# A change to a kernel

A Trainium2 kernel in raw Bass. Each change is traced through the code before it is run; then its result is given, and at the end why.

## The inputs

From the reference program:

~~~python
D_MODEL = 1024
BATCH = 1
SEQ = 512
DEPTH = 1
D_MIX = D_MODEL
N_MIXERS = 4
GROUP_W = D_MIX // N_MIXERS
HEAD_DIM = 64
N_HEADS_G = GROUP_W // HEAD_DIM
SSD_STATE = 128
SSD_CONV = 4
SSD_CHUNK = 128
RWKV_DECAY_LORA = 32
RWKV_A_LORA = 32
RWKV_GATE_LORA = 64
RWKV_GN_EPS = 64e-5
GLA_DK = GROUP_W // 2
GLA_HEAD_K = GLA_DK // N_HEADS_G
GLA_GATE_LORA = 16
GLA_GATE_TAU = 16.0
GLA_CHUNK = 64
MLSTM_CONV = 4
MLSTM_CHUNK = 64
N_EXPERTS = 32
TOP_K = 4
D_EXPERT = D_MODEL
SWIGLU_LIMIT = 7.0
SWIGLU_ALPHA = 1.702
EXPERT_BLOCK = 128
PLE_DIM = 256
DEEPNORM_ALPHA = (2 * DEPTH) ** 0.25
DEEPNORM_BETA = (8 * DEPTH) ** -0.25
LN_EPS = 1e-5
NORM_EPS = 1e-5
SSD_SPLITS = (GROUP_W, GROUP_W, SSD_STATE, SSD_STATE, N_HEADS_G)
RWKV_SPLITS = (GROUP_W, GROUP_W, GROUP_W, RWKV_DECAY_LORA, RWKV_A_LORA, RWKV_GATE_LORA)
GLA_SPLITS = (GLA_DK, GLA_DK, GROUP_W, GLA_GATE_LORA, GROUP_W)
MLSTM_SPLITS = (GROUP_W, GROUP_W, GROUP_W, N_HEADS_G, N_HEADS_G, GROUP_W)
DEPTH_2 = 2
def setup_inputs(seed=0):
    out = dict(first_inputs(seed))
    for name, value in second_inputs(seed + 1).items():
        if name != "x":
            out[name + "_2"] = value
    return out
def setup_inputs(seed=0):
    import zlib
    import numpy as np
    out = dict(_drawn_inputs(seed))
    spreads = {}
    factors = {'mlstm_i_b': 8.0,
     'da_lambda_2': 3.295,
     'da_norm_g_2': 21.443,
     'hg_lb_fwd_2': 8.0,
     'hg_lb_bwd_2': 8.0,
     'hg_norm_g_2': 29.585,
     'conv_b_2': 6.618,
     'mem_2': 3.163,
     'w_mem_kv_2': 3.192}
    for name, (base, spread) in spreads.items():
        noise = np.random.default_rng([zlib.crc32(name.encode()), seed]).standard_normal(out[name].shape)
        drawn = base * np.exp(spread * noise) if base else spread * noise
        out[name] = __import__('jax').numpy.asarray(drawn.astype(out[name].dtype))
    for name, factor in factors.items():
        out[name] = (out[name] * factor).astype(out[name].dtype)
    return out
~~~

## The kernel

This version passes the check below. Parts that the changes do not touch are left out, as marked.

~~~python
from contextlib import ExitStack, contextmanager
import numpy as np
import concourse.bass as bass
from concourse import mybir
F32 = mybir.dt.float32
I32 = mybir.dt.int32
F32R = mybir.dt.float32r
ALU = mybir.AluOpType
ACT = mybir.ActivationFunctionType
AX = mybir.AxisListType
P = 128
S = 512
# ... lines 13 to 138 left out
def stage(nc, *names):
    with ExitStack() as ctx:
        sems = [ctx.enter_context(nc.semaphore(n)) for n in names]
# ... lines 142 to 146 left out
def lasting(nc, *names):
    with ExitStack() as ctx:
        sems = [ctx.enter_context(nc.semaphore(n)) for n in names]
# ... lines 150 to 164 left out
class Kit:
# ... lines 166 to 179 left out
    def keep_busy(self, out, *widths):
        for n in widths:
            self.nc.tensor.matmul(out[:, 0:n], self.c("ident"), self.c("fwd", P, 0, n), start=True, stop=True)
# ... lines 183 to 206 left out
def project(K, w, n_tiles, kt, high, low, n, out, residual=None, alpha=1.0, ring=4):
# ... lines 208 to 283 left out
def parts_of(K, x, n=S):
# ... lines 285 to 289 left out
NORM_SEMS = ["x_mean", "x_centred", "x_squared", "x_var", "x_root", "x_inverse", "x_spread", "x_scaled", "x_biased",
             "x_high", "x_low"]
EARLY_SEMS = ["e_summed", "e_shift", "e_prepared", "e_centred", "e_squared"]
class Early:
    def __init__(self, K, x, m, mu, var, sq, sems):
        self.K, self.x, self.m, self.mu, self.var, self.sq = K, x, m, mu, var, sq
        self.summed, self.shift, self.prepared, self.centred, self.squared = sems
    def add(self, dve, total, j, made):
        if 1 <= j < self.m:
            dve.wait_ge(made, j + 1)
            if j >= 2:
                dve.wait_ge(self.summed, j - 1)
            self.K.nc.vector.tensor_tensor(total, self.x[:, 0, :] if j == 1 else total, self.x[:, j, :], ALU.add).then_inc(self.summed, 1)
    def pe_shift(self, pe, total):
        pe.wait_ge(self.summed, self.m - 1)
        weight = self.K.c("mean768" if self.m == 6 else "mean896", P, 0, 1).to_broadcast([P, P])
        self.K.nc.tensor.matmul(self.mu, weight, total, start=True, stop=True).then_inc(self.shift, 1)
    def pe_start(self, pe):
        self.K.nc.tensor.matmul(self.var[:, 0:P], self.K.c("ones"), self.K.c("zeros"), start=True, stop=False)
    def pe_square(self, pe, j):
        pe.wait_ge(self.squared, j + 1)
        quarter_sums(self.K, self.var, self.sq(j))
    def pe_offset(self, pe, j):
        pe.wait_ge(self.centred, j + 1)
        self.K.nc.tensor.matmul(self.mu, self.K.c("mean1024"), self.x[:, j, :], start=(j == self.m), stop=(j == DT - 1))
    def dve_prepare(self, dve, j, alpha):
        dve.wait_ge(self.shift, 1)
        self.K.nc.vector.scalar_tensor_tensor(self.x[:, j, :], self.x[:, j, :], alpha, self.mu, ALU.mult, ALU.subtract).then_inc(self.prepared, 1)
    def dve_centre(self, dve, j):
        self.K.nc.vector.tensor_tensor(self.x[:, j, :], self.x[:, j, :], self.mu, ALU.subtract).then_inc(self.centred, 1)
    def dve_take(self, dve, j, made):
        dve.wait_ge(self.prepared, j - self.m + 1)
        self.K.nc.vector.tensor_tensor(self.x[:, j, :], self.x[:, j, :], made, ALU.add).then_inc(self.centred, 1)
    def act_warm(self, act, spot=None):
        self.K.nc.scalar.activation(self.sq(DT - 1)[:, 0:1] if spot is None else spot, self.K.c("eps", P, 0, 1), ACT.Sqrt)
    def act_square(self, act, j):
        act.wait_ge(self.centred, j + 1)
        self.K.nc.scalar.activation(self.sq(j), self.x[:, j, :], ACT.Square).then_inc(self.squared, 1)
def quarter_sums(K, out, sq, weight=None, stop=False):
    weight = K.c("mean1024", P, 0, 32) if weight is None else weight
    for c in range(NT):
        mm = K.nc.tensor.matmul(out[32 * c:32 * c + 32, 0:P], weight, sq[:, c * P:(c + 1) * P], start=False, stop=stop)
    return mm
class Norm:
    def __init__(self, K, x, gain, bias, mu, spare, sq, root, sems, idle, high=None, low=None):
        self.idle = idle
        self.K, self.x, self.gain, self.bias, self.mu, self.spare, self.sq = K, x, gain, bias, mu, spare, sq
        self.root, self.high, self.low = root, high, low
        (self.mean_ready, self.centred, self.squared, self.var_ready, self.root_ready, self.inverse, self.spread,
         self.scaled, self.biased, self.high_ready, self.low_ready) = sems
    def mean_part(self, j):
        return self.K.nc.tensor.matmul(self.mu, self.K.c("mean1024"), self.x[:, j, :], start=(j == 0), stop=(j == DT - 1))
    def mean_of_sum(self, pe, total, summed):
        pe.wait_ge(summed, DT - 2)
        self.K.nc.tensor.matmul(self.mu, self.K.c("mean1024"), total, start=True, stop=False)
    def add_to_sum(self, dve, total, j, made, summed):
        if 1 <= j < DT - 1:
            dve.wait_ge(made, j + 1)
            if j >= 2:
                dve.wait_ge(summed, j - 1)
            self.K.nc.vector.tensor_tensor(total, self.x[:, 0, :] if j == 1 else total, self.x[:, j, :], ALU.add).then_inc(summed, 1)
    def pe_means(self, pe):
        for j in range(DT):
            mm = self.mean_part(j)
        mm.then_inc(self.mean_ready, 1)
    def pe(self, pe, between=None):
        nc, K = self.K.nc, self.K
        nc.tensor.matmul(self.spare[:, 0:P], K.c("ones"), K.c("zeros"), start=True, stop=False)
        K.keep_busy(self.idle, 384)
        for j in range(DT):
            K.keep_busy(self.idle, 192)
            pe.wait_ge(self.squared, j + 1)
            for c in range(NT):
                mm = nc.tensor.matmul(self.spare[32 * c:32 * c + 32, 0:P], K.c("mean1024", P, 0, 32), self.sq(j)[:, c * P:(c + 1) * P],
                                      start=False, stop=(j == DT - 1))
        mm.then_inc(self.var_ready, 1)
        if between is not None:
            between()
        K.keep_busy(self.idle, 384, 384)
        self.pe_spread(pe)
# ... lines 370 to 376 stand in the diff
        self.pe_spread(pe)
        self.K.keep_busy(self.idle, 384, 384)
    def pe_quarter_mean(self, pe):
        self.K.keep_busy(self.idle, 512)
        pe.wait_ge(self.mean_ready, 1)
        for c in range(NT):
            row = self.K.c("ident")[:, 32 * c:32 * c + 1].to_broadcast([P, P])
            mm = self.K.nc.tensor.matmul(self.mu[:, c * P:(c + 1) * P], row, self.root, start=True, stop=True)
        mm.then_inc(self.mean_ready, 1)
    def act_quarter_mean(self, act):
        self.K.nc.scalar.activation(self.root, self.mu[:, 0:P], ACT.Copy).then_inc(self.mean_ready, 1)
    def pe_spread(self, pe):
        nc, K = self.K.nc, self.K
        pe.wait_ge(self.inverse, 1)
        for c in range(NT):
            row = K.c("ident")[:, 32 * c:32 * c + 1].to_broadcast([P, P])
            mm = nc.tensor.matmul(self.spare[:, c * P:(c + 1) * P], row, self.root, start=True, stop=True)
        mm.then_inc(self.spread, 1)
    def act_squares(self, act):
        nc = self.K.nc
        for j in range(DT):
            act.wait_ge(self.centred, j + 1)
            nc.scalar.activation(self.sq(j), self.x[:, j, :], ACT.Square).then_inc(self.squared, 1)
        self.act_root(act)
    def act_root(self, act):
        nc = self.K.nc
        act.wait_ge(self.var_ready, 1)
        nc.scalar.activation(self.root, self.spare[:, 0:P], ACT.Sqrt, bias=self.K.c("eps", P, 0, 1)).then_inc(self.root_ready, 1)
    def act_results(self, act):
        nc = self.K.nc
        for j in range(DT):
            act.wait_ge(self.scaled, j + 1)
            if self.high is None:
                nc.scalar.activation(self.x[:, j, :], self.x[:, j, :], ACT.Identity, bias=self.bias(j)).then_inc(self.biased, 1)
            else:
                nc.scalar.activation(self.high[:, j, :], self.x[:, j, :], ACT.Identity, bias=self.bias(j)).then_inc(self.high_ready, 1)
    def act_bias(self, act, j):
        act.wait_ge(self.low_ready, j + 1)
        self.K.nc.scalar.activation(self.x[:, j, :], self.x[:, j, :], ACT.Identity, bias=self.bias(j)).then_inc(self.biased, 1)
    def dve(self, dve, mean_made):
        nc, K, x = self.K.nc, self.K, self.x
        dve.wait_ge(self.mean_ready, 2 if mean_made else 1)
        for j in range(DT):
            nc.vector.tensor_tensor(x[:, j, :], x[:, j, :], self.mu, ALU.subtract).then_inc(self.centred, 1)
        dve.wait_ge(self.centred, DT)
        dve.wait_ge(self.root_ready, 1)
        nc.vector.reciprocal(self.root, self.root).then_inc(self.inverse, 1)
        self.dve_results(dve)
    def act_early(self, act, offset):
        self.K.nc.scalar.activation(offset, self.mu, ACT.Square).then_inc(self.mean_ready, 1)
        self.act_root(act)
    def dve_early(self, dve):
# ... lines 429 to 441 stand in the diff
        dve.wait_ge(self.spread, 1)
        def low_part(j):
            dve.wait_ge(self.high_ready, j + 1)
# ... lines 445 to 451 stand in the diff
            if self.high is not None and j >= 2:
                low_part(j - 2)
        if self.high is not None:
            low_part(DT - 2)
            low_part(DT - 1)
def last_norm(K, x, gain, bias, out):
    nc = K.nc
    with ExitStack() as ctx:
        sq = K.sb(ctx, "sq", [P, DT, S])
        root = K.sb(ctx, "root", [P, P])
        idle = K.ps(ctx, "idle", [P, S])
        with stage(nc, *NORM_SEMS, "stored") as (block, *sems):
            norm = Norm(K, x, gain, bias, K.mu[:, :], K.spare[:, :], lambda j: sq[:, j, :], root[:, :], sems[:-1], idle[:, :])
            stored = sems[-1]
            @block.sync
            def _(sp):
                for j in range(DT):
                    sp.wait_ge(norm.biased, j + 1)
                    sp.dma_start(out[:, j, :], x[:, j, :]).then_inc(stored, 16)
                sp.wait_ge(stored, 16 * DT)
            @block.tensor
            def _(pe):
                norm.pe_early(pe, K.last_square, sq[:, 0, :])
            @block.scalar
            def _(act):
                norm.act_early(act, sq[:, 0, :])
                norm.act_results(act)
            @block.vector
            def _(dve):
                norm.dve_early(dve)
def transposes(K, items):
    nc = K.nc
    with ExitStack() as ctx:
        bank = K.ps(ctx, "bank", [P, 4, NT, P])
        with stage(nc, "turned", "taken_v", "taken_a") as (block, turned, taken_v, taken_a):
            @block.tensor
            def _(pe):
                for n, (src, dst) in enumerate(items):
                    rows, wide = src.shape[0], src.shape[1] // P
                    if n >= 4:
                        pe.wait_ge(taken_a if n % 2 else taken_v, (n - 4) // 2 + 1)
                    for j in range(wide):
                        mm = nc.tensor.transpose(bank[:, n % 4, j, 0:rows], src[:, j * P:(j + 1) * P],
                                                 K.c("ident", rows, 0, rows))
                    mm.then_inc(turned, 1)
            @block.vector
            def _(dve):
                for n, (src, dst) in enumerate(items):
                    if n % 2 == 0:
                        dve.wait_ge(turned, n + 1)
                        nc.vector.tensor_copy(dst, bank[:, n % 4, 0:src.shape[1] // P, 0:src.shape[0]]).then_inc(taken_v, 1)
            @block.scalar
            def _(act):
                for n, (src, dst) in enumerate(items):
                    if n % 2 == 1:
                        act.wait_ge(turned, n + 1)
                        nc.scalar.activation(dst, bank[:, n % 4, 0:src.shape[1] // P, 0:src.shape[0]], ACT.Copy).then_inc(taken_a, 1)
MEM_TILES = 8
MEMORY_SEMS = ["mem_in", "mem_split_h", "mem_split_l", "kv_loaded0", "kv_loaded1", "kv_high", "kv_low", "kv_product", "kv_taken", "kv_stored0", "kv_stored1"]
class MemoryTiles:
    def __init__(self, K, a, mem, raw, wh, wl, out):
        self.nc, self.a, self.mem, self.raw, self.wh, self.wl, self.out = K.nc, a, mem, raw, wh, wl, out
        self.high, self.low, self.count = K.mem_parts[:, 0, :, :], K.mem_parts[:, 1, :, :], 2 * MEM_TILES
    def signals(self, sems):
        self.mem_in, self.split_h, self.split_l = sems[0:3]
        self.loaded, (self.w_high, self.w_low, self.product, self.taken), self.stored = sems[3:5], sems[5:9], sems[9:11]
    def sync_mem(self, sp):
        sp.dma_start(self.mem, self.a["mem_2"]).then_inc(self.mem_in, 16)
    def sync_load(self, sp, t):
        if t >= 2:
            sp.wait_ge(self.w_low, t - 1)
        sp.dma_start(self.raw[t % 2][:, :], self.a["w_mem_kv_2"][t // MEM_TILES][t % MEM_TILES]).then_inc(self.loaded[t % 2], 16)
    def sync_store(self, sp, t):
        sp.wait_ge(self.taken, t + 1)
        sp.dma_start(self.a["mem_kv"][t // MEM_TILES][:, t % MEM_TILES, :], self.out[:, t % 2, :]).then_inc(self.stored[t % 2], 16)
    def sync_end(self, sp):
        for r in (0, 1):
            sp.wait_ge(self.stored[r], 16 * (self.count // 2))
    def tensor(self, pe, t, half, bank):
        if half == 0:
# ... lines 532 to 1191 left out
        py, pz, pzt = ([G[:, 2 * f + i, :].rearrange("p (g t) -> p g t", t=64) for i in range(2)] for f in range(3))
# ... lines 1193 to 1792 left out
def arrival(K, a, x, y, gates, kept, saved, gain, bias):
    nc = K.nc
    with ExitStack() as ctx:
# ... lines 1796 to 1821 left out
        bank = K.ps(ctx, "bank", [P, 2, S])
# ... lines 1823 to 1829 left out
        with stage(nc, *names, *NORM_SEMS) as (block, *sems):
# ... lines 1831 to 1870 left out
            def _(pe):
# ... lines 1872 to 1896 left out
                K.keep_busy(bank[:, 0, :], 512, 512)
# ... lines 1898 to 1901 left out
                norm.mean_part(DT - 1).then_inc(norm.mean_ready, 1)
# ... lines 1903 to 1922 left out
                K.keep_busy(mu[:, :], 512, 512, 512, 512)
# ... lines 1924 to 2031 left out
def mixture(K, a, x, place_y, gates, kept, saved, gain, shift):
# ... lines 2033 to 2035 left out
    with ExitStack() as ctx:
# ... lines 2037 to 2095 left out
        before = y[:, 0, P:2 * P - EXPERTS].rearrange("p (j e) -> p j e", j=NT - 1)
# ... lines 2097 to 2102 left out
        with stage(nc, *[f"loaded{r}" for r in range(RAW)], *[f"more_loaded{r}" for r in range(2 * PARTS)], "pair_gates", "first_mask", "first_placed", "first_high", "picked", "rank_made", "ranks_ready", "order_made", "order_ready", "back_made", "back_ready", "late_mixed", "mask_ready", "placed", "few_ready", "number_ready", "g_high", "copied", "gates_turned",
# ... lines 2104 to 2241 left out
            def _(pe):
# ... lines 2243 to 2334 left out
                K.keep_busy(pd[:, 1, :], 512)
# ... lines 2336 to 2355 left out
                K.keep_busy(pd[:, 1, :], 512)
# ... lines 2357 to 2380 left out
                K.keep_busy(pu[:, 3, :], 512)
# ... lines 2382 to 2385 left out
                K.keep_busy(pu[:, 3, :], 512)
# ... lines 2387 to 2742 left out
class Embedding:
    def __init__(self, K, ctx, sems, a, x, gain, bias, acc, bank, mu, spare):
        self.K, self.nc, self.a, self.x, self.acc, self.bank = K, K.nc, a, x, acc, bank
# ... lines 2746 to 2778 left out
    def tensor(self, pe):
        K, nc, x, norm, acc, bank = self.K, self.nc, self.x, self.norm, self.acc, self.bank
# ... lines 2781 to 2793 left out
        def turn(k):
            if k:
                K.keep_busy(norm.spare, 256)
# ... lines 2797 to 2828 left out
        norm.mean_part(DT - 1).then_inc(norm.mean_ready, 1)
        norm.pe(pe)
        nc.tensor.matmul(K.mu[:, 0:P], K.c("ones"), K.c("zeros"), start=True, stop=False)
        for j in range(DT):
            K.keep_busy(norm.idle, 192)
# ... lines 2834 to 2939 left out
def mixers(K, a, layer, x, cs, sn, gain, bias):
# ... lines 2941 to 2943 left out
    with ExitStack() as ctx:
# ... lines 2945 to 2950 left out
        with ExitStack() as c1:
# ... lines 2952 to 3046 left out
            with stage(nc, *names) as (block, *sems):
# ... lines 3048 to 3095 left out
                def _(pe):
# ... lines 3097 to 3396 left out
                    for i in range(1, 6):
                        if i == 1:
                            K.keep_busy(X0, 512, 512, 512)
                        level(1, i)
                        if i == 5:
                            K.keep_busy(X0, 512, 512)
# ... lines 3403 to 4080 left out
def feed_forward(K, a, layer, x, gain, bias):
# ... lines 4082 to 4087 left out
    with ExitStack() as ctx:
# ... lines 4089 to 4104 left out
        with stage(nc, "loaded0", "loaded1", "loaded2", "high_ready", "low_ready", "product", "centre", "sides", "silu", "full", "done",
                   "done_low", "taken", *EARLY_SEMS, *NORM_SEMS) as (block, *sems):
            loaded = sems[:3]
            high_ready, low_ready, product, centre, sides, silu, full, done, done_low, taken = sems[3:13]
# ... lines 4109 to 4198 left out
            def _(act):
# ... lines 4200 to 4212 left out
                def middle(n, g):
                    act.wait_ge(product, 2 * n + g + 1)
                    o = n + FT * g
                    nc.scalar.activation(cv[:, g, :], ps[:, n % 2, g, :], ACT.Identity, bias=K.cols[:, bcol + o:bcol + o + 1],
                                         scale=K.cols[:, wcol + 2 * FT + o:wcol + 2 * FT + o + 1]).then_inc(centre, 1)
# ... lines 4218 to 4242 left out
            def _(dve):
# ... lines 4244 to 4249 left out
                def left(n, g):
                    dve.wait_ge(centre, 2 * n + g + 1)
# ... lines 4252 to 4291 left out
        K.last_square = sq[:, DT - 1, :]
        K.ahead = [(raw[:, i, 0:D], next_high[i]) for i in range(FIRST_TILES)]
# ... lines 4294 to 4297 left out
        K.spare = K.ps(ctx, "x_var", [P, S])
# ... lines 4299 to 4346 left out
        K = Kit(nc, const, cols)
        K.mem_parts = mem_parts
# ... lines 4349 to 4361 left out
~~~

## The check

Each version is built for the chip and then run in the instruction-level simulator with its race detector on. The run must end, and the outputs must be finite and agree with the reference within bounds. A version can fail by a data race, a semaphore race, a deadlock, NaN or inf, wrong values, a read of memory that it has not written, or a refusal by the build. The simulator fills memory that was never written with NaN and refuses most reads of bytes that still belong to an earlier tile.

## Change 1, to the kernel above

~~~diff
--- before.py
+++ after.py
@@ -370,7 +370,7 @@
         K.keep_busy(self.idle, 384, 384)
     def pe_early(self, pe, last, offset):
         quarter_sums(self.K, self.spare, last)
-        self.K.keep_busy(self.idle, 512)
+        self.K.keep_busy(self.idle, 192)
         pe.wait_ge(self.mean_ready, 1)
         quarter_sums(self.K, self.spare, offset, self.K.c("minus128", P, 0, 1).to_broadcast([P, 32]), True).then_inc(self.var_ready, 1)
         self.K.keep_busy(self.idle, 384, 384)
@@ -429,13 +429,12 @@
         nc, x = self.K.nc, self.x
         def centre(j):
             nc.vector.tensor_tensor(x[:, j, :], x[:, j, :], self.mu, ALU.subtract).then_inc(self.centred, 1)
-        dve.wait_ge(self.mean_ready, 1)
-        centre(0)
-        centre(1)
+        for j in range(3):
+            centre(j)
         dve.wait_ge(self.root_ready, 1)
         nc.vector.reciprocal(self.root, self.root).then_inc(self.inverse, 1)
-        centre(2)
         centre(3)
+        centre(4)
         self.dve_results(dve, centre)
     def dve_results(self, dve, centre=None):
         nc, x = self.K.nc, self.x
@@ -445,7 +444,7 @@
             nc.vector.scalar_tensor_tensor(self.low[:, j, :], x[:, j, :], self.bias(j), self.high[:, j, :], ALU.add, ALU.subtract).then_inc(self.low_ready, 1)
         for j in range(DT):
             if centre is not None:
-                if j in (2, 3, 4, 5):
+                if j in (3, 4, 5):
                     centre(j + 2)
                 dve.wait_ge(self.centred, j + 1)
             nc.vector.scalar_tensor_tensor(x[:, j, :], x[:, j, :], self.gain(j), self.spare, ALU.mult, ALU.mult).then_inc(self.scaled, 1)
~~~

### Trace

1. The hunks.
 - `pe_early`: `keep_busy(self.idle, 512)` becomes 192, which touches PSUM tile `idle` and constants `ident` and `fwd`.
 - `dve_early`, start: `dve.wait_ge(self.mean_ready, 1)` goes, and `centre(0..2)` now run first. They read `x[:, j, :]` and `mu` and write `x`, with `centred` +1 each.
 - `dve_early`, after the reciprocal: `centre(3)`, `centre(4)` replace `centre(2)`, `centre(3)`.
 - `dve_results`: the tuple becomes `(3, 4, 5)`, so the in-loop calls are `centre(5)`, `centre(6)`, `centre(7)`.

2. Filler width: is 192 legal? `keep_busy` issues `matmul(out[:, 0:n], ident, fwd[0:n], start=True, stop=True)`. Here n = 192 writes 768 bytes per partition of `idle`, inside one 2 KiB bank. `pe` already uses the same width with `self.idle`. Nothing printed in `last_norm` reads `idle`, and no semaphore hangs on it. Only time changes.

3. Coverage of the tiles, with DT = 8. Before: 0, 1, then 2, 3, then 4, 5, 6, 7 at j = 2..5. After: 0, 1, 2, then 3, 4, then 5, 6, 7 at j = 3, 4, 5. Each tile is centred once, so no value is lost or subtracted twice.

4. Is each tile centred before it is scaled?
 - At j = 0, `wait_ge(self.centred, 1)` follows five issued centres.
 - At j = 2 the wait is for 3, with five issued.
 - At j = 3, `centre(5)` is issued, then the wait is for 4.
 - At j = 5, `centre(7)` brings the total to 8 and the wait is for 6.
 - At j = 7 the wait is for 8, and 8 is the final count.
 Every threshold is reachable, and the increments come from VectorE alone in its FIFO order. The read-after-write on `x[:, j, :]` is covered by `dve.wait_ge(self.centred, j + 1)`.

5. Does removing the wait leave `mean_ready` inconsistent? `act_early` still increments it to 1, and `pe_early` still waits for 1 before reading `offset`. The chain runs on: `var_ready`, `act_root`, `root_ready`, reciprocal, `inverse`, `pe_spread`, `spread`. None of these needs VectorE to wait on `mean_ready`, so there is no cycle. No other increment can satisfy a wait in its place.

6. Is the content of `mu` complete when `centre(0)` reads it? In this stage no printed PE instruction writes `mu`: `pe_early` writes `spare` and `idle`, and `pe_spread` writes `spare`. The sums come from the earlier stage through `Early.pe_offset`. The lines that close a stage are left out, but `act_early` itself reads `mu` with no wait, so both readers rest on the same boundary. Stale means are not shown by these lines.

7. What did the removed wait order, then? The only increment behind it is `activation(offset, self.mu, ACT.Square).then_inc(self.mean_ready, 1)`. That is a ScalarE read of `mu`, [128, 512] fp32, a whole 2 KiB bank over all four quadrants. VectorE's `centre(0)` reads the same bank and the same quadrants. Before, completion of the Square came first; now both instructions are the first of their queues in the stage, with no semaphore between them.

8. Do two reads conflict? The Trainium skill's PSUM page says that no two of the three engines may access one bank in one partition in the same cycle, reads against reads included. It reports ScalarE-read with VectorE-read raising `PSUM_COLLISION`, with readers mostly getting wrong data. Could timing keep them apart? The Square streams 512 elements per lane, and three centres of 512 elements follow each other on VectorE from the same start. Nothing orders them, and an overlap is the natural schedule.

9. Could a later semaphore separate them? `root_ready` is waited for only after `centre(0..2)`, so it protects `centre(3)` onward but none of the first three. ScalarE's other PSUM read is `spare`, ordered by `var_ready`; VectorE first reads `spare` after `spread`, which follows `act_root`. That bank stays clean.

10. Do the moved centres touch ScalarE's `x` accesses? `act_results` handles tile j after `scaled` reaches j + 1, while later centres take tiles j + 2 and up. Those are disjoint slices. The store of `x[:, j, :]` waits for `biased`.

11. Weighing. Counts, values and liveness hold. The one opening is the unordered pair on the `mu` bank: ScalarE's Square against VectorE's `centre(0)` to `centre(2)`. Since both are reads, a detector that looks only for writes would let it through, and that is the remaining chance of a pass. The forecast is a PSUM bank conflict between two engines.

Verdict before the run: it fails with a data race (chance of passing: 27 in 100).

### Result

The version failed with a data race.

~~~text
PsumBankConflict: PSUM bank conflict (core 0): DVE READ(x_mu_87) and the earlier Activation READ(x_mu_87) both use PSUM bank 0, partitions 0-31, and nothing orders them: the earlier instruction is Activation instruction #1131 and engine DVE is only synchronized with Activation instructions through #1130.
Prior Instruction I-16142 : ACT Activation out=[dt.float32@sg_206_set:[[1024, 128], [1, 512]]] in=[dt.float32@x_mu_87_set:[[512, 128], [1, 512]], 0, 1, 0] func=ActivationFunctionType.Square  update:S[x_mean]++1
Current Instruction I-16550 : DVE TensorTensor out=[dt.float32@x_set:[[4096, 128], [1, 512]]] in=[dt.float32@x_set:[[4096, 128], [1, 512]], dt.float32@x_mu_87_set:[[512, 128], [1, 512]]] op=AluOpType.subtract  update:S[x_centred]++1
~~~

## Trying a fix

Step 7 found this fault: Activation #1131 is the `Square` in `act_early`, the DVE TensorTensor is a `centre` subtraction, and both read `x_mu_87` in bank 0. DVE is synchronized only through #1130, so the removed `mean_ready` wait must return before the first centre.

~~~diff
--- before.py
+++ after.py
@@ -430,4 +430,5 @@
         def centre(j):
             nc.vector.tensor_tensor(x[:, j, :], x[:, j, :], self.mu, ALU.subtract).then_inc(self.centred, 1)
+        dve.wait_ge(self.mean_ready, 1)
         for j in range(3):
             centre(j)
~~~

The Square's own increment now precedes every VectorE read of `mu`, so the bank is never shared without order. The wait needs 1, which `act_early` supplies without waiting on VectorE, so no cycle arises. The three early centres, the new order and the 192 filler stay; each tile is still centred once before scaling. A second hidden conflict is the small remaining risk. Chance of passing: 95 in 100.

The patched version passed the check.

The pass confirms that the restored wait cures the fault; the patched version was not run on a chip. "must return before the first centre" is too strong: an order is needed, and a ScalarE wait for `centred` at 3 before the Square would give one too. Given up is the removal of the wait, and with it the overlap of the Square with the first centres. The pass does not test the 192 filler or the new centre order alone.

## Why change 1 failed

The rule that decides the case is in the message and in the Trainium skill's PSUM page: accesses of two different engines to one bank and quadrant must be kept apart in time even when both only read, and the check asks for an order between them. Before the change, the wait on `mean_ready` ahead of `centre(0)` kept the two reads apart.

A run on a chip would be harmed if the reads overlap, which is likely since both can start as the stage opens (not run): the page reports `PSUM_COLLISION`, status 1004, and mostly wrong data for colliding readers.

The trace in hindsight. Steps 7 and 8 decided it, and both hold. The step 11 doubt, that a detector might look only for writes, is settled: the message objects to two READs. Step 9's claim that `root_ready` protects `centre(3)` onward agrees with the code, since the Square precedes `act_root` in ScalarE's FIFO and `pe_early` waits for `mean_ready`. Step 6 rested partly on left-out lines, the close of the previous stage. The message says nothing of the PE writes to `mu`; that the patched version passed while `act_early` still reads `mu` with no wait agrees with the step. Recounted, the centres are 3 + 2 + 3 = 8.

To carry over. When a wait is removed or work is moved above it, list what every increment behind it had finished, PSUM reads included: a ScalarE read and a VectorE read of one bank and quadrant need an order just as a write and a read do.
